# A change to a kernel

A Trainium2 kernel in Tile. Each change is traced through the code before it is run; then its result is given, and at the end why.

## The inputs

From the reference program:

~~~python
D_MODEL = 1024
BATCH = 1
SEQ = 256
DEPTH = 1
HEAD_DIM = 64
CONV_CH = 256
CONV_WIDTH = 31
N_Q_HEADS = 12
N_KV_HEADS = 4
Q_PER_KV = N_Q_HEADS // N_KV_HEADS
NSA_WIDTH = N_Q_HEADS * HEAD_DIM
MIX_WIDTH = CONV_CH + NSA_WIDTH
KV_WIDTH = N_KV_HEADS * HEAD_DIM
CMP_LEN = 32
CMP_STRIDE = 16
CMP_HIDDEN = 256
SEL_BLOCK = 64
SEL_TOPK = 8
WINDOW = 512
Q_BLOCK = 64
N_BRANCH = 3
FORCED_BONUS = 1000.0
D_FF = -(-8 * D_MODEL // (3 * 256)) * 256
IN_COLS = 2 * CONV_CH + NSA_WIDTH + 6 * KV_WIDTH + N_BRANCH * N_Q_HEADS
EPS = 1e-6
DEPTH_2 = 2
N_MIXERS = 2
N_RWKV_LAYERS = (DEPTH_2 + 1) // 2
N_DSA_LAYERS = DEPTH_2 // 2
N_META = 16
D_FF_2 = 2816
NORM_EPS = 1e-6
ROPE_DIM = HEAD_DIM // 4
ROPE_THETA = 500000.0
RWKV_HEADS = D_MODEL // HEAD_DIM
D_DECAY_LORA = 64
D_AAA_LORA = 64
D_GATE_LORA = 160
RWKV_LN_EPS = 64e-5
ATT_HEADS = D_MODEL // HEAD_DIM
ATT_KV_HEADS = 4
ATT_GROUP = ATT_HEADS // ATT_KV_HEADS
IDX_HEADS = 8
IDX_DIM = 64
TOPK_MAX = 256
Q_BLOCK_2 = 128
def setup_inputs(seed=0):
    out = dict(first_inputs(seed))
    for name, value in second_inputs(seed + 1).items():
        if name != "x":
            out[name + "_2"] = value
    return out
def setup_inputs(seed=0):
    import zlib
    import numpy as np
    out = dict(_drawn_inputs(seed))
    spreads = {}
    factors = {'conv_b': 3.152,
     'conv_ln_b': 4.774,
     'cmp_k_pe': 4.954,
     'rk_w1_2': 3.674,
     'rk_w2_2': 3.62,
     'rk_k_k_2': 3.376,
     'rk_lnx_g_2': 3.051,
     'rk_lnx_b_2': 2.901,
     'at_q_g_2': 8.0,
     'at_k_g_2': 8.0}
    for name, (base, spread) in spreads.items():
        noise = np.random.default_rng([zlib.crc32(name.encode()), seed]).standard_normal(out[name].shape)
        drawn = base * np.exp(spread * noise) if base else spread * noise
        out[name] = jnp.asarray(drawn.astype(out[name].dtype))
    for name, factor in factors.items():
        out[name] = (out[name] * factor).astype(out[name].dtype)
    return out
~~~

## The kernel

This version passes the check below. Parts that the changes do not touch are left out, as marked.

~~~python
import math
from contextlib import ExitStack
import numpy as np
import concourse.bass as bass
import concourse.tile as tile
from concourse import mybir
from concourse._compat import with_exitstack
F32 = mybir.dt.float32
F32R = mybir.dt.float32r
F16 = mybir.dt.float16
AF = mybir.ActivationFunctionType
OP = mybir.AluOpType
# ... lines 13 to 15 left out
SEQ = 256
# ... lines 17 to 23 left out
for _name, _w in [("attn_norm", 8), ("ffn_norm", 8), ("final_norm", 8),
# ... lines 25 to 27 left out
                  ("lnx_g", 8), ("lnx_b", 8), ("q_g", 1), ("k_g", 1),
# ... lines 29 to 34 left out
for _k, _group in enumerate([
        [("ident", 128), ("ones", 128), ("bones", 128)],
        [("dist", 384), ("cmpb", 360), ("slope", 180), ("qsl", 6)],
        [("smask", 128), ("reset", 272), ("comp", 128), ("mask4", 64), ("id2", 64), ("m8u", 64)],
        [("causal", 416), ("ropec", 272), ("ropes", 272), ("perm", 128), ("hones", 2)]]):
    _n = 0
    for _name, _w in _group:
        CST[_name] = (_k, _n, _w)
        _n += _w
    NCST.append(_n)
def alibi_slopes(n):
    def pow2(m):
        start = 2.0 ** (-8.0 / m)
        return [start ** (i + 1) for i in range(m)]
    c = 2 ** math.floor(math.log2(n))
    s = pow2(n) if c == n else pow2(c) + pow2(2 * c)[0::2][: n - c]
    return np.asarray(s, dtype=np.float32)
# ... lines 52 to 58 stand in the diff
        c[k][:, o:o + w] = v.reshape(128, w)
    put("ident", np.eye(128, dtype=np.float32))
    put("ones", np.ones((128, 128), np.float32))
    same = (p[:, None] // 64 == p[None, :] // 64).astype(np.float32)
    put("bones", same)
    dist = np.zeros((128, 384), np.float32)
    for off, qt, nk in ((0, 0, 128), (128, 1, 256)):
        d = (qt * 128 + p[:, None] - np.arange(nk)[None, :]).astype(np.float32)
        dist[:, off:off + nk] = np.where(d >= 0, d, np.float32(1e30))
    put("dist", dist)
    n = np.arange(15)
    cb = np.zeros((128, 2, 12, 15), np.float32)
    sl = np.zeros((128, 12, 15), np.float32)
    qsl = np.zeros((128, 6), np.float32)
    for qt in range(2):
        tq = qt * 128 + p
        dd = tq[:, None].astype(np.float32) - (n[None, :] * 16 + np.float32(15.5))
        ok = n[None, :] * 16 + 31 <= tq[:, None]
        for h in range(12):
            g, r = divmod(h, 3)
            b, t = g % 2, (g // 2) * 3 + r
            cb[:, qt, b * 6 + t] = np.where(ok, dd, np.float32(1e32))
# ... lines 81 to 85 left out
    ca = np.zeros((128, 416), np.float32)
# ... lines 87 to 89 left out
    inv = (np.float32(500000.0) ** (-np.arange(0, 16, 2, dtype=np.float32) / np.float32(16))).astype(np.float32)
    ang = np.arange(T2, dtype=np.float32)[None, :] * inv[:, None]
    rc = np.ones((128, T2), np.float32)
    rs = np.zeros((128, T2), np.float32)
    pm = np.zeros((128, 128), np.float32)
# ... lines 95 to 107 left out
    put("smask", np.where(t < 64, (s < t), (s <= t - 64)).astype(np.float32))
    m4 = np.zeros((128, 2, 2, 16), np.float32)
    for i in range(16):
        for b in (0, 32):
            m4[b + i, :, 0] = i < np.arange(16)
            m4[b + i, :, 1] = i <= np.arange(16)
    put("mask4", m4)
    q = np.arange(64)[None, :]
    put("id2", (p[:, None] % 64 == q).astype(np.float32))
    m8 = (p[:, None] % 64) // 8 == q // 8
    put("m8u", m8.astype(np.float32))
    r = np.ones((128, T2), np.float32)
    for c0, _ in CHUNKS:
        r[:, c0] = 0.0
    put("reset", r)
    cm = np.zeros((128, 8, 16), np.float32)
# ... lines 124 to 130 stand in the diff
@with_exitstack
def network(ctx: ExitStack, tc, A, out, phases, dbg_full):
    nc = tc.nc
    cons = ctx.enter_context(tc.tile_pool(name="cons", bufs=1))
    xp = ctx.enter_context(tc.tile_pool(name="xp", bufs=2))
    sm = ctx.enter_context(tc.tile_pool(name="sm", bufs=2))
    psp = ctx.enter_context(tc.tile_pool(name="psp", bufs=8, space=PSUM))
    H = cons.tile([128, 8, T2], F32, name="H")
    vec = cons.tile([128, NVEC], F32, name="vec")
    csts = {}
    def load_const(i, pool):
        csts[i] = pool.tile([128, NCST[i]], F32, name=f"cst{i}")
        nc.sync.dma_start(csts[i], A[f"cst{i}"])
# ... lines 144 to 146 left out
    epsr = cons.tile([128, 1], F32, name="epsr")
    nc.vector.memset(epsr, 64e-5)
    def V(name, i=0, n=1):
        o, w = VEC[name]
        return vec[:, o + i:o + i + n]
# ... lines 152 to 154 left out
    ident, ones, bones = C("ident"), C("ones"), C("bones")
    def ps_tile():
        return psp.tile([128, 512], F32, name="ps")
    def in_turn(items, every=1, lead=0):
        live, n = [], 0
        items = iter(items)
        more = True
        while more or live:
            if more and (n == 0 or (n >= lead and (n - lead) % every == 0)):
                g = next(items, None)
                more = g is not None
                if more:
                    live.extend(g if isinstance(g, tuple) else (g,))
            n += 1
            live = [g for g in live if next(g, live) is not live]
    W_ = {"n": 0, "raw": (2, 4)}
# ... lines 171 to 177 left out
    wp = [ctx.enter_context(tc.tile_pool(name="wp", bufs=3, reuse_waits="tile", side="right"))]
    def more_weights():
        W_["ctx"] = ExitStack()
        wp.append(W_["ctx"].enter_context(tc.tile_pool(name="wq", bufs=3, reuse_waits="tile", side="right")))
# ... lines 182 to 184 left out
    def weight_tiles(names=("raw", "whi", "wlo")):
        i = W_["n"] % len(wp)
        W_["n"] += 1
        return [wp[i].tile([128, 1024], F32 if name == "raw" else F32R, name=name,
                           bufs=W_["raw"][i] if name == "raw" else None) for name in names]
    def stream(src, parts=128):
        his, los = [], []
        for c in range(0, src.shape[-1], 1024):
            n = min(1024, src.shape[-1] - c)
            raw, hi, lo = (x[:parts, :n] for x in weight_tiles())
            nc.sync.dma_start(raw, src[:, c:c + n])
            split(hi, lo, raw)
            his.append(hi)
            los.append(lo)
        return Cols(his), Cols(los)
    def mm3(ps, whi, wlo, xhi, xlo, nk):
        for k in range(nk):
            nc.tensor.matmul(ps, whi(k), xhi(k), start=(k == 0), stop=False)
            nc.tensor.matmul(ps, whi(k), xlo(k), start=False, stop=False)
            nc.tensor.matmul(ps, wlo(k), xhi(k), start=False, stop=(k == nk - 1))
    def split(hi, lo, src):
        nc.scalar.activation(hi, src, AF.Copy)
        nc.vector.tensor_tensor(lo, src, hi.bitcast(F32), op=OP.subtract)
    class Stats:
# ... lines 209 to 215 left out
        def add(self, c, src, t, g=1.0):
            if c == 0:
                nc.scalar.activation(self.acc[:, t], src, AF.Square, scale=g)
            elif c < 7:
                sq = sm.tile([128, T2], F32, name="sq")[:, t]
# ... lines 221 to 250 left out
    class Prep:
        def __init__(self, g, t0, T):
            self.g, self.t0, self.T = g, t0, T
            self.xhi = xp.tile([128, 8, T2], F32R, name="xhi")
            self.xlo = xp.tile([128, 8, T2], F32R, name="xlo")
# ... lines 256 to 269 left out
    class FinalPrep:
        def __init__(self):
            self.T = T2
            self.xhi = xp.tile([128, 8, T2], F32R, name="xhi")
            self.xlo = xp.tile([128, 8, T2], F32R, name="xlo")
# ... lines 275 to 321 left out
    def add_out(o, ps, scale, t0, T, nxt):
        h = H[:, o, t0:t0 + T]
        nc.vector.scalar_tensor_tensor(h, ps, scale, h, op0=OP.mult, op1=OP.add)
        nxt.chunk(o)
    def project_out(w, kx, nxt, t0, T, ws=(), ahead=()):
        n = w.shape[0]
        cols = w.shape[2] // 8
        for u in range(n):
            hi, lo = ws[u] if u < len(ws) else stream(w[u])
            if u == n - 1:
                nxt.first = [stream(a) for a in ahead]
            for i in range(8 // n):
                ps = ps_tile()[:, :T]
                mm3(ps, lambda k: hi[:, k * cols + i * 128:k * cols + (i + 1) * 128],
                    lambda k: lo[:, k * cols + i * 128:k * cols + (i + 1) * 128],
                    lambda k: kx[k][0], lambda k: kx[k][1], len(kx))
                add_out(u * (8 // n) + i, ps, 1.0, t0, T, nxt)
    def ffn(prep, wgu, wd, scale, t0, mk_next):
        T = prep.T
        first = getattr(prep, "first", ())
        with tc.tile_pool(name="ffn", bufs=2, reuse_waits="tile") as fp:
# ... lines 343 to 362 left out
            nxt = mk_next()
# ... lines 364 to 370 left out
    def mixing1(prep, mk_next):
        T = SEQ
        with tc.tile_pool(name="m1", bufs=1, reuse_waits="tile") as mp, \
                tc.tile_pool(name="m1w", bufs=2, reuse_waits="tile") as wk:
# ... lines 375 to 380 left out
            gates = mp.tile([128, 2, 36], F32, name="gates")
# ... lines 382 to 404 left out
            def conv():
# ... lines 406 to 418 left out
                pm_ = ps_tile()[:, :T]
# ... lines 420 to 424 left out
                sq = wk.tile([128, 2, T], F32, name="csq", bufs=1)
# ... lines 426 to 462 left out
                w1 = [w.bitcast(F32) for i in range(2) for w in weight_tiles(("whi", "wlo"))]
# ... lines 464 to 495 left out
            def gate():
                ps = tile_z(*stream(A["wgate"]), 0, cols=36, m=36)
                yield
                gT = wk.tile([128, T], F32, name="kr")[:36]
                nc.vector.tensor_tensor(gT, ps, rs[:36], op=OP.mult)
                yield
                pg = ps_tile()[:, :72].rearrange("p (a b) -> p a b", a=2)
# ... lines 503 to 534 left out
            def cmp_branch(qt):
# ... lines 536 to 562 left out
                        w = xp.tile([128, 8, T2], F32R, name="xlo" if b else "xhi").bitcast(F32)
                        pcT.append(w[:15, :6, :T])
                for i in range(4):
                    pt = ps_tile()[:15, :384].rearrange("p (h q) -> p h q", h=3)
# ... lines 567 to 569 left out
            def head(t, b):
# ... lines 571 to 588 left out
                for qt in range(2):
                    for br in range(2):
                        nc.scalar.activation(sbs[qt][:, br], sbs[qt][:, br], AF.Exp, scale=-1.0,
                                             bias=st[:, 0, qt, br:br + 1], accum_out=st[:, 1, qt, br:br + 1])
# ... lines 593 to 634 left out
            nxt = mk_next()
# ... lines 636 to 638 left out
    def rwkv(prep, mk_next):
        T = T2
        with tc.tile_pool(name="rk", bufs=1, reuse_waits="tile") as rp, \
                tc.tile_pool(name="rkw", bufs=2, reuse_waits="tile") as wk:
            load_const(2, rp)
            kT = rp.tile([128, 8, T], F32, name="kT")
            kk = rp.tile([128, 8, T], F32, name="kk")
# ... lines 646 to 652 left out
            ws = [stream(A["wk"][j]) for j in range(6)]
            prep.finish()
            hn_ctx = ExitStack()
            hp = hn_ctx.enter_context(tc.tile_pool(name="rkh", bufs=2, reuse_waits="tile"))
# ... lines 657 to 659 left out
            def mixer(i, pool):
                nb = 1 if pool is hp else None
                xhi = pool.tile([128, 8, T], F32R, name="xhi", bufs=nb)
                xlo = pool.tile([128, 8, T], F32R, name="xlo", bufs=nb)
# ... lines 664 to 686 left out
            def lora(i, x, w):
# ... lines 688 to 690 left out
                split(wah[:, i], wal[:, i], tw)
            def lora2(j):
                w2 = rp.tile([64, 256], F32, name="w2")
                nc.sync.dma_start(w2, A["lora2"][j])
                w2h = rp.tile([64, 256], F32R, name="w2h", bufs=2)
                w2l = rp.tile([64, 256], F32R, name="w2l", bufs=2)
                split(w2h, w2l, w2)
                return w2h, w2l
            def glora(i, x):
                n = (128, 32)[i]
                ps = cols(stream(A["g1a" if i == 0 else "g1b"]), x, n, 0, n)
                tg = hp.tile([128, T], F32, name="tw", bufs=1)[:n]
                nc.scalar.activation(tg, ps, AF.Tanh, scale=0.5)
                nc.vector.tensor_scalar(tg, tg, 0.5, 0.5, op0=OP.mult, op1=OP.add)
                split(g1h[:n, i], g1l[:n, i], tg)
            pn = ps_tile()[:16, :T]
            comp = C("comp")
            sqs = []
            def key(j, ps):
                sq = hp.tile([128, T], F32, name="ksa", bufs=2)
                nc.scalar.activation(sq, ps, AF.Square, scale=V("k_k", j))
                nc.scalar.activation(kT[:, j], ps, AF.Copy)
                nc.scalar.activation(kk[:, j], ps, AF.Copy, scale=V("k_k", j))
                sqs.append(sq)
            def key_sum(j):
                nc.tensor.matmul(pn, comp[:, j * 16:(j + 1) * 16], sqs[j], start=(j == 0), stop=(j == 7))
            xk, chunk = mixer(2, xp)
            pss = [ps_tile()[:, :T] for j in range(4)]
            def shift(c):
                if c < 8:
                    nc.vector.scalar_tensor_tensor(hn[:, c, 1:], H[:, c], V("g01", c), prep.rs,
                                                   op0=OP.mult, op1=OP.mult)
                    eng = nc.gpsimd if c else nc.vector
                    eng.tensor_tensor(xx[:, c], hn[:, c, 0:T], hn[:, c, 1:], op=OP.subtract)
            with tc.manual_schedule(engines={mybir.EngineType.DVE}):
                shift(0)
                for c in range(8):
                    shift(c + 1)
                    chunk(c, nc.vector)
                    for j in range(4):
                        dense(pss[j], ws[j], xk, c, c + 1)
# ... lines 732 to 736 left out
            xw = mixed(1, xp)
            for j in range(4, 8):
                ps = cols(ws[j] if j < 6 else stream(A["wk"][j]), xk, 128)
                key_sum(j - 1)
                key(j, ps)
                if j == 5:
                    wl = stream(A["lora1"])
                    xa = mixed(4, hp)
            key_sum(7)
            rn = wk.tile([128, T], F32, name="ksq")[:16]
            nc.scalar.activation(rn, pn, AF.Sqrt)
            nc.vector.tensor_scalar(rn, rn, 1e-12, None, op0=OP.max)
            nc.vector.reciprocal(rn, rn)
            lora(0, xw, wl)
            xv = mixed(3, xp)
            lora(1, xa, wl)
            xg = mixed(5, hp)
            xr = mixed(0, xp)
            w2s = [lora2(0)]
# ... lines 756 to 775 stand in the diff
            A4 = rq.tile([128, 8, 2, 16], F32, name="A4")
            AR4 = rq.tile([128, 8, 2, 2, 16], F32, name="AR4")
            BK4 = rq.tile([128, 8, 2, 32], F32, name="BK4")
            V4 = rq.tile([128, 8, 16], F32, name="V4")
            ZF = rq.tile([128, 8, 2, 64], F32, name="ZF")
            nc.gpsimd.memset(AR4, 0.0)
            nc.gpsimd.memset(BK4, 0.0)
            sp_ = sctx.enter_context(tc.tile_pool(name="rks", bufs=2, reuse_waits="tile"))
            zs = []
            for i in range(4):
                z = sp_.tile([128, 2, 64], F32, name=f"Z{i}", bufs=1)
# ... lines 787 to 795 stand in the diff
                return ap[:, :256].rearrange("p (c t) -> p c t", c=4)
            def hsl(h):
                return slice(h * 64, (h + 1) * 64)
            def pair(j):
                w2h, w2l = w2s[j]
                ur = stream(A["wr"][j])
                sw, sa = full("sw"), full("sa")
                for i, s in enumerate((sw, sa)):
                    ps = ps_tile()[:, :T]
                    sl = slice(i * 128, (i + 1) * 128)
                    mm3(ps, lambda k: w2h[:, sl], lambda k: w2l[:, sl], lambda k: wah[:, i], lambda k: wal[:, i], 1)
                    nc.scalar.activation(s, ps, AF.Tanh, bias=half[:, i, j:j + 1], scale=0.5)
                kn, k_ = kk[:, j], kT[:, j]
# ... lines 809 to 811 left out
                for s in (sw, sa):
                    nc.vector.tensor_scalar(s, s, 0.5, 0.5, op0=OP.mult, op1=OP.add)
                lw, lp, W = full("lw"), full("lp"), full("W")
                nc.vector.tensor_tensor_scan(lw, C("reset"), sw, 0.0, op0=OP.mult, op1=OP.add)
                nc.gpsimd.tensor_tensor(lp, lw, sw, op=OP.subtract)
                yield
                dense(pr, ur, xr, 2, 4)
                wends = sp_.tile([128, 4], F32, name="wends", bufs=3)
                nc.scalar.activation(W, lw, AF.Exp, scale=ec)
                nc.scalar.activation(wends, lw[:, 63:256:64], AF.Exp, scale=ec)
                nc.scalar.activation(lp, lp, AF.Exp, scale=ec)
                Wi = lw
                nc.scalar.activation(Wi, lw, AF.Exp, scale=-ec)
                am = sw
                nc.vector.tensor_scalar(am, sa, 1.0, V("k_a", j), op0=OP.subtract, op1=OP.mult)
                pb = ps_tile()[:, :T]
                spread_to(pb, j, parts)
                nc.vector.tensor_tensor(kn, kn, pb, op=OP.mult)
                yield
                dense(pr, ur, xr, 4, 6)
                uv = stream(A["wv"][j])
                if j < 7:
                    w2s.append(lora2(j + 1))
                nc.vector.scalar_tensor_tensor(k_, am, 1.0, k_, op0=OP.add, op1=OP.mult)
# ... lines 836 to 838 left out
                AR = sp_.tile([128, 4, 2, 64], F32, name="AR", bufs=3)
                BK = sp_.tile([128, 4, 2, 64], F32, name="BK")
                nc.vector.scalar_tensor_tensor(AR[:, :, 0], c4(kn), -1.0, c4(lp), op0=OP.mult, op1=OP.mult)
                nc.vector.scalar_tensor_tensor(A4[:, j, 0], kn[:, 256:], -1.0, lp[:, 256:], op0=OP.mult,
# ... lines 843 to 849 left out
                nc.vector.tensor_tensor(A4[:, j, 1], pr[:, 256:], W[:, 256:], op=OP.mult)
                nc.vector.scalar_tensor_tensor(am, pr, V("r_k", j), k_, op0=OP.mult, op1=OP.mult)
                nc.gpsimd.tensor_tensor(BK4[:, j, 0, :16], kn[:, 256:], sa[:, 256:], op=OP.mult)
                nc.gpsimd.tensor_tensor(BK4[:, j, 1, :16], k_[:, 256:], Wi[:, 256:], op=OP.mult)
                yield
                dense(pv, uv, xv, 2, 4)
                GS = sp_.tile([128, 2, 4, 128], F32, name="GS", bufs=3)
                for h in range(2):
                    nc.gpsimd.tensor_copy(AR4[hsl(h), j, h], A4[hsl(h), j])
                    pg = ps_tile().rearrange("p (c t) -> p c t", c=4)
# ... lines 860 to 867 left out
                def values():
# ... lines 869 to 874 left out
                    pt = ps_tile()[:64, :]
# ... lines 876 to 882 left out
                pl = ps_tile()[:64, :].rearrange("p (h c t) -> p h c t", h=2, c=4)
# ... lines 884 to 898 left out
                pt = ps_tile()
# ... lines 900 to 917 left out
                px, pu = grid(), grid()
# ... lines 919 to 923 left out
                px = grid()
# ... lines 925 to 929 left out
                for step in range(3):
                    E = sp_.tile([128, 4, 64], F16, name="E")
                    pe = grid()
                    products(pe, (LI, X))
                    nc.vector.tensor_tensor(E, pe[:, 0], idc, op=OP.add)
                    yield
                    px = grid()
                    products(px, (Y, E), (E, Y))
                    nc.vector.tensor_tensor(XYf if step == 2 else XY, XY, px, op=OP.add)
                    yield
                Ef = sp_.tile([128, 4, 64], F32, name="Ef", bufs=1)
                XF = sp_.tile([64, 2, 4, 64], F32, name="XF", bufs=2)
                pe = grid()
                products(pe, (Lf, XYf[:, 0]))
                nc.vector.tensor_tensor(Ef, pe[:, 0], idc, op=OP.add)
                yield
                px = grid()
                products(px, (XYf[:, 1], Ef))
                for h in range(2):
                    nc.vector.tensor_tensor(XF[:, h], XYf[hsl(h), 0], px[hsl(h), 0], op=OP.add)
                yield
                Z = None
                for c in range(4):
                    prh = ps_tile()[:64, :128].rearrange("p (h i) -> p h i", h=2)
                    if c:
                        nc.tensor.matmul(prh, AR[:, c, 0], Z, start=True, stop=False)
                    for h in range(2):
                        nc.tensor.matmul(prh[:, h], GS[64:128, h, c, 0:64], SV[64:128, c, h], start=(c == 0),
                                         stop=(c == 0 or h == 1))
                    R = sp_.tile([64, 2, 64], F32, name="R")
                    nc.vector.tensor_copy(R, prh)
                    wend = wends[:, c:c + 1]
                    zn = ZF[:, j] if c == 3 else zs[2 * (j % 2) + c % 2]
                    if c:
                        zw = sp_.tile([128, 2, 64], F32, name="zw", bufs=1)
                        nc.scalar.activation(zw, Z, AF.Copy, scale=wend)
                    yield
                    psa = ps_tile()[:64, :128].rearrange("p (h i) -> p h i", h=2)
                    for h in range(2):
                        nc.tensor.matmul(psa[:, h], XF[:, h, c], R[:, h], start=True, stop=True)
                    nc.vector.tensor_copy(SV[0:64, c], psa)
# ... lines 971 to 974 left out
                    for h in range(2):
                        hs = hsl(h)
                        if c:
                            nc.vector.scalar_tensor_tensor(zn[hs, h], pz[hs], wend[hs], zw[hs, h],
                                                           op0=OP.mult, op1=OP.add)
                        else:
                            nc.vector.tensor_scalar(zn[hs, h], pz[hs], wend[hs], None, op0=OP.mult)
                    py = ps_tile()[:, :64]
                    if c:
                        nc.tensor.matmul(py, Z, AR[:, c, 1], start=True, stop=False)
                    for h in range(2):
                        nc.tensor.matmul(py[hsl(h)], SV[:, c, h], GS[:, h, c, 64:], start=(c == 0), stop=True)
                    nc.scalar.activation(kT[:, j, c * 64:(c + 1) * 64], py, AF.Copy)
                    Z = zn
                    yield
                done.append(j)
                y = kT[:, j, :256]
                pm_ = ps_tile()[:, :256]
                nc.tensor.matmul(pm_, bones, y, start=True, stop=True)
                nc.vector.scalar_tensor_tensor(y, pm_, -1.0 / 64, y, op0=OP.mult, op1=OP.add)
# ... lines 995 to 1036 stand in the diff
                    if lev < 2:
                        nc.scalar.activation(XU4[:, :, 16:], px[:, :, 16:], AF.Copy)
# ... lines 1039 to 1135 stand in the diff
        with tc.tile_pool(name="ds", bufs=1, reuse_waits="tile") as dp, \
                tc.tile_pool(name="dsw", bufs=2, reuse_waits="tile") as wk:
            load_const(3, dp)
            causal, rc, rsn, perm = C("causal"), C("ropec"), C("ropes"), C("perm")
            qi = dp.tile([128, 4, SEQ], F32, name="qi")
            ki = dp.tile([128, T], F32, name="ki")
            wi = dp.tile([128, 2, 8], F32, name="wi")
            kT = dp.tile([128, 2, T], F32, name="dk")
            qT = dp.tile([128, 8, SEQ], F32, name="dq")
            vtok = dp.tile([128, 3, 256], F32, name="dv")
            mask = dp.tile([128, 416], F32, name="dmask")
            qs = dp.tile([128, 2, 16], F32, name="qs")
            ngq = dp.tile([128, 1], F32, name="ngq")
            nc.vector.tensor_scalar(ngq, V("q_g"), -1.0, None, op0=OP.mult)
            ohi = dp.tile([128, 8, SEQ], F32R, name="dohi")
            olo = dp.tile([128, 8, SEQ], F32R, name="dolo")
            def tile_z(hi, lo, c0, stride, m, t0):
                ps = ps_tile()[:m, :T - t0]
                mm3(ps, lambda k: hi[:, k * stride + c0:k * stride + c0 + m],
                    lambda k: lo[:, k * stride + c0:k * stride + c0 + m],
                    lambda k: prep.xhi[:, k, t0:], lambda k: prep.xlo[:, k, t0:], 8)
                return ps
            def rope(dst, x, p, t0):
# ... lines 1159 to 1161 left out
                t1 = wk.tile([128, T], F32, name="rp")[:p, :n]
                nc.gpsimd.tensor_tensor(t1, x, rc[:p, t0:], op=OP.mult)
                t2 = wk.tile([128, T], F32, name="rq")[:p, :n]
                nc.vector.tensor_tensor(t2, pp, rsn[:p, t0:], op=OP.mult)
                nc.gpsimd.tensor_tensor(dst, t1, t2, op=OP.add)
            def index_keys():
                hi, lo = stream(A["dwi"])
                ps = tile_z(hi, lo, 0, 72, 72, 0)
                yield
                kw_ = wk.tile([72, T], F32, name="kiw", bufs=1)
# ... lines 1172 to 1176 left out
                for qt in range(2):
                    nc.tensor.transpose(pw[:, qt], kw_[64:72, META + qt * 128:META + (qt + 1) * 128],
                                        ident[64:72, 64:72])
                nc.vector.tensor_scalar(wi, pw, float(8 ** -0.5 * 64 ** -0.5), None, op0=OP.mult)
            units = {}
            def unit(name, t):
                if t % 2 == 0:
                    units[name] = stream(A[name][t // 2] if len(A[name].shape) == 3 else A[name])
                return units[name]
            def index_query(t):
# ... lines 1187 to 1189 left out
                x = wk.tile([128, SEQ], F32, name="x", bufs=3)
# ... lines 1191 to 1193 left out
            def select(qt):
# ... lines 1195 to 1198 left out
                sc = wk.tile([128, T], F32, name="isc")[:, :nk]
# ... lines 1200 to 1221 left out
            def key(i):
# ... lines 1223 to 1227 left out
                sq = wk.tile([128, T], F32, name="dsq")
# ... lines 1229 to 1254 left out
            def query(t):
# ... lines 1256 to 1262 left out
                sq = wk.tile([128, SEQ], F32, name="qsq")
# ... lines 1264 to 1276 left out
            def head(t, b):
# ... lines 1278 to 1291 left out
                for qt, (off, nk) in enumerate(qts):
                    nc.scalar.activation(sb[:, off:off + nk], sb[:, off:off + nk], AF.Exp, scale=-1.0,
                                         bias=st[:, qt:qt + 1], accum_out=st[:, 2 + qt:3 + qt])
# ... lines 1295 to 1332 left out
            nxt = mk_next()
# ... lines 1334 to 1353 left out
    if first:
        raw, whi, wlo = (Cols(x) for x in zip(weight_tiles(), weight_tiles()))
# ... lines 1356 to 1378 left out
def pack_cols(w, unit):
    k, n = w.shape
    return np.ascontiguousarray(w.reshape(k // 128, 128, n // unit, unit).transpose(2, 1, 0, 3)
                                .reshape(n // unit, 128, (k // 128) * unit))
def chan(v):
    return v.reshape(-1, 128).T
def pack(I):
    A = {}
    x, meta = I["x"][0], I["meta_2"]
    A["hx"] = np.ascontiguousarray(np.concatenate([meta, x], 0).T.reshape(8, 128, T2).transpose(1, 0, 2))
    vec = np.zeros((128, NVEC), np.float32)
# ... lines 1390 to 1398 left out
    put("conv_b", I["conv_b"][0].reshape(2, 128).T)
    put("ln_g", I["conv_ln_g"][0].reshape(2, 128).T)
    put("ln_b", I["conv_ln_b"][0].reshape(2, 128).T)
    put("conv_w", I["conv_w"][0].reshape(31, 2, 128).transpose(2, 1, 0).reshape(128, 62))
    put("mix", chan(I["rk_mix_2"][0]))
    for n, k in (("w0", "rk_w0_2"), ("a0", "rk_a0_2"), ("k_k", "rk_k_k_2"), ("k_a", "rk_k_a_2"),
                 ("lnx_g", "rk_lnx_g_2"), ("lnx_b", "rk_lnx_b_2")):
        put(n, chan(I[k][0]))
    put("r_k", chan(I["rk_r_k_2"][0].reshape(1024)))
    put("q_g", np.concatenate([I["at_q_g_2"][0]] * 2)[:, None])
    put("k_g", np.concatenate([I["at_k_g_2"][0]] * 2)[:, None])
    for n in "kv":
        put("pe_" + n, I[f"cmp_{n}_pe"][0].reshape(16, 128).T)
        w1 = I[f"cmp_{n}_w1"][0].reshape(16, 128, 256).transpose(1, 0, 2)
        A["w1" + n] = np.ascontiguousarray(w1.reshape(128, 4, 1024).transpose(1, 0, 2))
    w2k = I["cmp_k_w2"][0].reshape(2, 128, 64)
    put("w2k", np.concatenate([w2k, w2k], 2).transpose(1, 0, 2).reshape(128, 256))
    put("w2v", I["cmp_v_w2"][0].reshape(2, 128, 64).transpose(1, 0, 2).reshape(128, 128))
    A["vec"] = vec
    cst, A["esel"] = constants()
    for i, c in enumerate(cst):
        A[f"cst{i}"] = c
    w = I["w_in"][0]
    qcols = w[:, 512:1280].reshape(1024, 2, 2, 3, 64).transpose(0, 1, 3, 2, 4).reshape(1024, 768)
# ... lines 1423 to 1426 left out
    v2 = np.concatenate([vs, vw], 1).reshape(2, 4, 128, 512).transpose(0, 2, 1, 3).reshape(2, 128, 2048)
    A["win"] = np.ascontiguousarray(np.concatenate([np.stack(units), v2, pack_cols(qcols, 256)], 0))
    wg = w[:, 2816:2852].reshape(1024, 2, 2, 3, 3).transpose(0, 4, 2, 1, 3).reshape(1024, 36)
    A["wgate"] = pack_cols(wg, 36)[0]
    wo = I["w_out"][0]
    nsa = wo[256:].reshape(2, 2, 3, 64, 1024).transpose(0, 2, 1, 3, 4).reshape(768, 1024)
    A["wout"] = pack_cols(np.concatenate([wo[:256], nsa], 0), 256)
    f2i, f2o = I["ffn_w_in_2"], I["ffn_w_out_2"]
    gus = [I["w_gate_up"][0], f2i[0, 0], f2i[0, 1], f2i[1, 0], f2i[1, 1]]
    ds = [I["w_down"][0], f2o[0, 0], f2o[0, 1], f2o[1, 0], f2o[1, 1]]
    for i in range(5):
        A[f"wgu{i}"] = np.ascontiguousarray(
            gus[i].reshape(8, 128, 2, NF, 128).transpose(3, 1, 0, 2, 4).reshape(NF, 128, 2048))
# ... lines 1440 to 1445 stand in the diff
    l2 = np.stack([I["rk_w2_2"][0], I["rk_a2_2"][0]], 1).reshape(64, 2, 8, 128)
    A["lora2"] = np.ascontiguousarray(l2.transpose(2, 0, 1, 3).reshape(8, 64, 256))
    g2 = np.zeros((2, 128, 1024), np.float32)
    g2[0] = I["rk_g2_2"][0][:128]
    g2[1, :32] = I["rk_g2_2"][0][128:]
    A["g2"] = g2
    w = I["at_w_in_2"][0]
    q = w[:, :1024].reshape(1024, 2, 2, 4, 64).transpose(0, 1, 3, 2, 4).reshape(1024, 1024)
    A["dq"] = pack_cols(q, 256)
    A["dk"] = pack_cols(w[:, 1024:1280], 256)[0]
    A["dv"] = pack_cols(w[:, 1280:1536], 256)[0]
    A["dqi"] = pack_cols(w[:, 1536:2048], 256)
    A["dwi"] = pack_cols(w[:, 2048:2120], 72)[0]
    wo = I["at_w_o_2"][0].reshape(2, 2, 4, 64, 1024).transpose(0, 2, 1, 3, 4).reshape(1024, 1024)
    A["dwo"] = pack_cols(wo, 256)
    return A
def build(arrays, phases=(0, 8), dbg_full=False):
    import concourse.bacc as bacc
    nc = bacc.Bacc("TRN2", target_bir_lowering=False, num_devices=1)
    args = {n: nc.dram_tensor("in_" + n, a.shape, F32, kind="ExternalInput").ap() for n, a in arrays.items()}
# ... lines 1466 to 1469 left out
def kernel(**inputs):
    from concourse.bass_utils import run_bass_kernel_spmd
# ... lines 1472 to 1475 left out
    return np.ascontiguousarray(o.transpose(2, 1, 0).reshape(1, SEQ, D))
~~~

## The check

Each version is built for the chip and then run in the instruction-level simulator with its race detector on. The run must end, and the outputs must be finite and agree with the reference within bounds. A version can fail by a data race, a semaphore race, a deadlock, NaN or inf, wrong values, a read of memory that it has not written, or a refusal by the build. The simulator fills memory that was never written with NaN and refuses most reads of bytes that still belong to an earlier tile. Tile gives a tile its slot at its first write; tiles of one tag take their slots in the order in which the code first writes them, while other ready work may be reordered; a deadlock over slots is found when the kernel is built.

## Change 1, to the kernel above

~~~diff
--- before.py
+++ after.py
@@ -52,7 +52,7 @@
 SLOPES = alibi_slopes(12)
 def constants():
     c = [np.zeros((128, n), np.float32) for n in NCST]
-    e = np.zeros((16, 1024), np.float32)
+    e = np.zeros((48, 1024), np.float32)
     p = np.arange(128)
     def put(name, v):
         k, o, w = CST[name]
@@ -124,7 +124,7 @@
     for j in range(8):
         for h in range(2):
             cm[h * 64:(h + 1) * 64, j, 2 * j + h] = 1.0
-            e[2 * j + h, j * 128 + h * 64:j * 128 + (h + 1) * 64] = 1.0
+            e[2 * j + h::32, j * 128 + h * 64:j * 128 + (h + 1) * 64] = 1.0
     put("comp", cm)
     put("hones", same[:, ::64])
     return c, e
@@ -756,20 +756,21 @@
             for i in range(2):
                 glora(i, xg)
             def spread(x, p):
-                parts = p.tile([16, 2, T], F32R, name="parts", bufs=1)[:, :, :x.shape[-1]]
-                split(parts[:, 0], parts[:, 1], x)
+                parts = p.tile([48, T], F32R, name="parts", bufs=1)[:, :x.shape[-1]]
+                nc.gpsimd.memset(parts.bitcast(F32), 0.0)
+                nc.scalar.activation(parts[0:16], x, AF.Copy)
+                nc.vector.tensor_tensor(parts[32:48], x, parts[0:16].bitcast(F32), op=OP.subtract)
                 return parts
             def spread_to(ps, j, parts):
-                for i in range(2):
-                    nc.tensor.matmul(ps, esel[:, j * 128:(j + 1) * 128], parts[:, i], start=(i == 0), stop=(i == 1))
+                nc.tensor.matmul(ps, esel[:, j * 128:(j + 1) * 128], parts, start=True, stop=True)
             hn_ctx.close()
             fewer_weights()
             ec = -math.exp(-0.5)
             smask, mask4, id2, m8 = C("smask"), C("mask4"), C("id2"), C("m8u")
             sctx = ExitStack()
             rq = sctx.enter_context(tc.tile_pool(name="rq", bufs=1, reuse_waits="tile"))
-            esel = rq.tile([16, 1024], F32R, name="esel")
-            raw = weight_tiles(["raw"])[0][:16]
+            esel = rq.tile([48, 1024], F32R, name="esel")
+            raw = weight_tiles(["raw"])[0][:48]
             nc.sync.dma_start(raw, A["esel"])
             nc.scalar.activation(esel, raw, AF.Copy)
             parts = spread(rn, rp)
@@ -787,9 +788,8 @@
                 nc.gpsimd.memset(z, 0.0)
                 zs.append(z)
             nc.gpsimd.memset(ZF, 0.0)
-            pvr = ps_tile()[:16, :256]
-            pv4 = {}
-            done, summed = [], []
+            pvr = {}
+            done, summed, gated, normed = [], [], [], []
             def full(name):
                 return sp_.tile([128, T], F32, name=name)
             def c4(ap):
@@ -995,42 +995,43 @@
                 sq = wk.tile([128, T], F32, name="ksq")[:, :256]
                 nc.scalar.activation(sq, y, AF.Square)
                 yield
-                nc.tensor.matmul(pvr, comp[:, j * 16:(j + 1) * 16], sq, start=(j == 0), stop=(j == 7))
+                if j % 4 == 0:
+                    pvr[j // 4] = ps_tile()[:16, :256]
+                nc.tensor.matmul(pvr[j // 4], comp[:, j * 16:(j + 1) * 16], sq, start=(j % 4 == 0), stop=(j % 4 == 3))
                 summed.append(j)
-            def tail():
-                GS4 = rq.tile([64, 8, 64], F32, name="GS4")
+            def tail(g):
+                js = slice(4 * g, 4 * g + 4)
+                GS4 = rq.tile([64, 4, 64], F32, name="GS4")
                 GH = GS4.rearrange("p j (h x t) -> p (j h) x t", h=2, x=2)
-                XU4 = rq.tile([16, 16, 32], F32, name="XU4")
-                L4 = rq.tile([16, 16, 16], F32, name="L4")
-                SV4 = sp_.tile([128, 2, 4, 128], F32, name="GS", bufs=3)[:64].rearrange("p a b c -> p (a b c)")
+                XU4 = rq.tile([16, 8, 32], F32, name="XU4")
+                L4 = rq.tile([16, 8, 16], F32, name="L4")
+                SV4 = rq.tile([64, 8, 64], F32, name="SV4")
                 nc.gpsimd.memset(SV4, 0.0)
-                SV4 = SV4.rearrange("p (j i) -> p j i", j=16)
-                pg = ps_tile()[:64, :].rearrange("p (j x) -> p j x", j=8)
+                pg = ps_tile()[:64, :256].rearrange("p (j x) -> p j x", j=4)
+                for j in range(4):
+                    nc.tensor.matmul(pg[:, j], BK4[:, 4 * g + j], AR4[:, 4 * g + j], start=True, stop=True)
+                nc.vector.tensor_tensor(GS4, pg, mask4[:64, None, :].to_broadcast([64, 4, 64]), op=OP.mult)
+                pt = ps_tile()[:16, :]
+                for j in range(4):
+                    nc.tensor.transpose(pt[:, j * 128:(j + 1) * 128], V4[:, 4 * g + j], ident)
+                nc.scalar.activation(SV4[32:48], pt.rearrange("p (j i) -> p j i", j=8), AF.Copy)
+                yield
+                pl = ps_tile()[:16, :128].rearrange("p (j t) -> p j t", j=8)
                 for j in range(8):
-                    nc.tensor.matmul(pg[:, j], BK4[:, j], AR4[:, j], start=True, stop=True)
-                nc.vector.tensor_tensor(GS4, pg, mask4[:64, None, :].to_broadcast([64, 8, 64]), op=OP.mult)
-                for i in range(2):
-                    pt = ps_tile()[:16, :]
-                    for j in range(4):
-                        nc.tensor.transpose(pt[:, j * 128:(j + 1) * 128], V4[:, 4 * i + j], ident)
-                    nc.scalar.activation(SV4[32:48, 8 * i:8 * i + 8], pt.rearrange("p (j i) -> p j i", j=8), AF.Copy)
-                yield
-                pl = ps_tile()[:16, :256].rearrange("p (j t) -> p j t", j=16)
-                for j in range(16):
                     nc.tensor.transpose(pl[:, j], GH[0:16, j, 0], ident[:16, :16])
                 nc.scalar.activation(L4, pl, AF.Copy)
                 nc.gpsimd.tensor_copy(XU4[:, :, 16:], GH[0:16, :, 0])
                 nc.vector.tensor_tensor(XU4[:, :, 0:16], GH[0:16, :, 0],
-                                        ident[:16, None, :16].to_broadcast([16, 16, 16]), op=OP.add)
+                                        ident[:16, None, :16].to_broadcast([16, 8, 16]), op=OP.add)
                 yield
                 for lev in range(4):
                     a, b = (0 if lev else 16), (32 if lev < 2 else 16)
-                    px = ps_tile()[:16, :].rearrange("p (j t) -> p j t", j=16)
-                    for j in range(16):
+                    px = ps_tile()[:16, :256].rearrange("p (j t) -> p j t", j=8)
+                    for j in range(8):
                         nc.tensor.matmul(px[:, j, a:b], L4[:, j], XU4[:, j, a:b], start=True, stop=True)
                     if lev < 3:
-                        pl = ps_tile()[:16, :256].rearrange("p (j t) -> p j t", j=16)
-                        for j in range(16):
+                        pl = ps_tile()[:16, :128].rearrange("p (j t) -> p j t", j=8)
+                        for j in range(8):
                             nc.tensor.matmul(pl[:, j], XU4[:, j, 16:], L4[:, j], start=True, stop=True)
                     if lev:
                         nc.vector.tensor_tensor(XU4[:, :, 0:16], XU4[:, :, 0:16], px[:, :, 0:16], op=OP.add)
@@ -1039,97 +1040,121 @@
                     if lev < 3:
                         nc.vector.tensor_copy(L4, pl)
                     yield
-                while len(done) < 8:
+                while len(done) < 4 * g + 4:
                     yield
-                R4 = sp_.tile([128, 2, 4, 128], F32, name="GS", bufs=3)[:16].rearrange("p a b c -> p (a b c)")
-                R4 = R4.rearrange("p (j i) -> p j i", j=16)
-                for i in range(2):
-                    prh = ps_tile()[:16, :].rearrange("p (j i) -> p j i", j=8)
-                    for jj in range(4):
-                        j = 4 * i + jj
-                        nc.tensor.matmul(prh[:, 2 * jj:2 * jj + 2], A4[:, j, 0], ZF[:, j], start=True, stop=False)
-                        for h in range(2):
-                            nc.tensor.matmul(prh[:, 2 * jj + h], GH[32:64, 2 * j + h, 0], SV4[32:64, 2 * j + h],
-                                             start=False, stop=(h == 1))
-                    nc.vector.tensor_copy(R4[:, 8 * i:8 * i + 8], prh)
-                yield
-                for i in range(2):
-                    psa = ps_tile()[:16, :].rearrange("p (j i) -> p j i", j=8)
-                    for j in range(8):
-                        nc.tensor.matmul(psa[:, j], XU4[:, 8 * i + j, 0:16], R4[:, 8 * i + j], start=True, stop=True)
-                    nc.vector.tensor_copy(SV4[0:16, 8 * i:8 * i + 8], psa)
-                yield
-                py = ps_tile()[:, :128].rearrange("p (j t) -> p j t", j=8)
+                R4 = rq.tile([16, 8, 64], F32, name="R4")
+                prh = ps_tile()[:16, :].rearrange("p (j i) -> p j i", j=8)
+                for jj in range(4):
+                    nc.tensor.matmul(prh[:, 2 * jj:2 * jj + 2], A4[:, 4 * g + jj, 0], ZF[:, 4 * g + jj],
+                                     start=True, stop=False)
+                    for h in range(2):
+                        j = 2 * jj + h
+                        nc.tensor.matmul(prh[:, j], GH[32:64, j, 0], SV4[32:64, j], start=False, stop=(h == 1))
+                nc.vector.tensor_copy(R4, prh)
+                yield
+                psa = ps_tile()[:16, :].rearrange("p (j i) -> p j i", j=8)
                 for j in range(8):
-                    nc.tensor.matmul(py[:, j], ZF[:, j], A4[:, j, 1], start=True, stop=False)
+                    nc.tensor.matmul(psa[:, j], XU4[:, j, 0:16], R4[:, j], start=True, stop=True)
+                nc.vector.tensor_copy(SV4[0:16], psa)
+                yield
+                py = ps_tile()[:, :64].rearrange("p (j t) -> p j t", j=4)
+                for j in range(4):
+                    nc.tensor.matmul(py[:, j], ZF[:, 4 * g + j], A4[:, 4 * g + j, 1], start=True, stop=False)
                     for h in range(2):
                         nc.tensor.matmul(py[hsl(h), j], SV4[:, 2 * j + h], GH[:, 2 * j + h, 1], start=False, stop=True)
-                y4 = kT[:, :, 256:]
-                ys = sp_.tile([128, 8, 16], F32, name="ys", bufs=1)
+                ys = rq.tile([128, 4, 16], F32, name="ys")
                 nc.scalar.activation(ys, py, AF.Copy)
                 yield
-                pm_ = ps_tile()[:, :128].rearrange("p (j t) -> p j t", j=8)
+                y4 = kT[:, js, 256:]
+                pm_ = ps_tile()[:, :64].rearrange("p (j t) -> p j t", j=4)
                 nc.tensor.matmul(pm_, bones, ys, start=True, stop=True)
                 nc.vector.scalar_tensor_tensor(y4, pm_, -1.0 / 64, ys, op0=OP.mult, op1=OP.add)
                 nc.scalar.activation(ys, y4, AF.Square)
                 yield
-                pv4[0] = ps_tile()[:16, :16]
-                for j in range(8):
-                    nc.tensor.matmul(pv4[0], comp[:, j * 16:(j + 1) * 16], ys[:, j], start=(j == 0), stop=(j == 7))
+                pv4 = ps_tile()[:16, :16]
+                for j in range(4):
+                    jc = 4 * g + j
+                    nc.tensor.matmul(pv4, comp[:, jc * 16:(jc + 1) * 16], ys[:, j], start=(j == 0), stop=(j == 3))
+                parts = spread_norm(pv4, 16)
+                yield
+                pb = ps_tile()[:, :64].rearrange("p (j t) -> p j t", j=4)
+                for j in range(4):
+                    spread_to(pb[:, j], 4 * g + j, parts)
+                def each(name):
+                    return V(name, 4 * g, 4)[:, :, None].to_broadcast([128, 4, 16])
+                nc.vector.tensor_tensor(y4, y4, pb, op=OP.mult)
+                nc.vector.tensor_tensor(y4, y4, each("lnx_g"), op=OP.mult)
+                nc.vector.tensor_tensor(y4, y4, each("lnx_b"), op=OP.add)
+                nc.vector.tensor_tensor(y4, y4, kk[:, js, 256:], op=OP.add)
+                normed.append(g)
+            def spread_norm(ps, n):
+                rv = wk.tile([128, T], F32, name="ksq")[:16, :n]
+                nc.scalar.activation(rv, ps, AF.Sqrt, bias=epsr[:16], scale=1.0 / 64)
+                nc.vector.reciprocal(rv, rv)
+                return spread(rv, rq)
+            def norms(g):
+                while len(summed) < 4 * g + 4:
+                    yield
+                parts = spread_norm(pvr[g], 256)
+                yield
+                for j in range(4 * g, 4 * g + 4):
+                    pb = ps_tile()[:, :256]
+                    spread_to(pb, j, parts)
+                    y = kT[:, j, :256]
+                    nc.vector.tensor_tensor(y, y, pb, op=OP.mult)
+                    nc.scalar.activation(y, y, AF.Identity, scale=V("lnx_g", j), bias=V("lnx_b", j))
+                    nc.gpsimd.tensor_tensor(y, y, kk[:, j, :256], op=OP.add)
+                    yield
+                normed.append(g)
             def gates():
                 gw = [stream(A["g2"][i]) for i in range(2)]
                 n_of = (128, 32)
-                gT.append(xp.tile([128, 8, T], F32R, name="xhi").bitcast(F32))
+                gT = xp.tile([128, 8, T], F32R, name="xhi").bitcast(F32)
                 for j in range(8):
                     pg = ps_tile()[:, :T]
                     mm3(pg, lambda k: gw[k][0][:n_of[k], j * 128:(j + 1) * 128],
                         lambda k: gw[k][1][:n_of[k], j * 128:(j + 1) * 128],
                         lambda k: g1h[:n_of[k], k], lambda k: g1l[:n_of[k], k], 2)
-                    nc.scalar.activation(gT[0][:, j], pg, AF.Copy)
+                    nc.scalar.activation(gT[:, j], pg, AF.Copy)
+                    gated.append(gT[:, j])
                     yield
-            def spread_norm(ps, n):
-                rv = wk.tile([128, T], F32, name="ksq")[:16, :n]
-                nc.scalar.activation(rv, ps, AF.Sqrt, bias=epsr[:16], scale=1.0 / 64)
-                nc.vector.reciprocal(rv, rv)
-                return spread(rv, rp)
-            def norms():
-                while len(summed) < 8:
+            def outputs(g):
+                while normed.count(g) < 2 or len(gated) < 4 * g + 4:
                     yield
-                parts = spread_norm(pvr, 256)
-                for i, name in enumerate(("xhi", "xlo")):
-                    oT.append(xp.tile([128, 8, T], F32R, name=name))
-                yield
-                for j in range(8):
-                    pb = ps_tile()[:, :256]
-                    spread_to(pb, j, parts)
-                    yn = full("sw")[:, :256]
-                    nc.vector.tensor_tensor(yn, kT[:, j, :256], pb, op=OP.mult)
-                    nc.scalar.activation(yn, yn, AF.Identity, scale=V("lnx_g", j), bias=V("lnx_b", j))
-                    nc.gpsimd.tensor_tensor(yn, yn, kk[:, j, :256], op=OP.add)
-                    nc.vector.tensor_tensor(yn, yn, gT[0][:, j, :256], op=OP.mult)
-                    split(oT[0][:, j, :256], oT[1][:, j, :256], yn)
+                if g == 0:
+                    oT.extend(xp.tile([128, 8, T], F32R, name=name) for name in ("xhi", "xlo"))
+                for j in range(4 * g, 4 * g + 4):
+                    yn = wk.tile([128, T], F32, name="ksq")
+                    nc.vector.tensor_tensor(yn, kT[:, j], gated[j], op=OP.mult)
+                    split(oT[0][:, j], oT[1][:, j], yn)
                     yield
-            gT, oT = [], []
-            in_turn([pair(j) for j in range(8)] + [(tail(), gates(), norms())], every=9, lead=7)
-            parts = spread_norm(pv4[0], 16)
-            pb = ps_tile()[:, :128].rearrange("p (j t) -> p j t", j=8)
-            for j in range(8):
-                spread_to(pb[:, j], j, parts)
-            yn = sp_.tile([128, 8, 16], F32, name="ys", bufs=1)
-            def each(name):
-                return V(name, 0, 8)[:, :, None].to_broadcast([128, 8, 16])
-            nc.vector.tensor_tensor(yn, kT[:, :, 256:], pb, op=OP.mult)
-            nc.vector.tensor_tensor(yn, yn, each("lnx_g"), op=OP.mult)
-            nc.vector.tensor_tensor(yn, yn, each("lnx_b"), op=OP.add)
-            nc.vector.tensor_tensor(yn, yn, kk[:, :, 256:], op=OP.add)
-            nc.vector.tensor_tensor(yn, yn, gT[0][:, :, 256:], op=OP.mult)
-            ohi, olo = oT
-            split(ohi[:, :, 256:], olo[:, :, 256:], yn)
-            ws = [stream(A["wo"][j]) for j in range(3)]
+            def project(g, u, w, nxt=None):
+                for i in range(2):
+                    o = 2 * u + i
+                    ps = ps_tile()[:, :T]
+                    dense4 = [slice(i * 512 + k * 128, i * 512 + (k + 1) * 128) for k in range(4)]
+                    mm3(ps, lambda k: w[0][:, dense4[k]], lambda k: w[1][:, dense4[k]],
+                        lambda k: oT[0][:, 4 * g + k], lambda k: oT[1][:, 4 * g + k], 4)
+                    if nxt:
+                        add_out(o, ps, 1.0, 0, T, nxt)
+                    else:
+                        nc.vector.tensor_tensor(H[:, o], H[:, o], ps, op=OP.add)
+            def first_half():
+                yield from outputs(0)
+                for u in range(4):
+                    project(0, u, stream(A["wo"][0, u]))
+                    yield
+            oT = []
+            in_turn([pair(j) for j in range(6)] + [(pair(6), tail(0), norms(0)), pair(7)]
+                    + [(tail(1), gates(), norms(1), first_half())], every=9, lead=7)
+            for _ in outputs(1):
+                pass
+            ws = [stream(A["wo"][1, u]) for u in range(2)]
             sctx.close()
             more_weights()
             nxt = mk_next()
-            project_out(A["wo"], [(ohi[:, k], olo[:, k]) for k in range(8)], nxt, 0, T, ws)
+            for u in range(4):
+                project(1, u, ws[u] if u < 2 else stream(A["wo"][1, u]), nxt)
         return nxt
     def dsa(prep, mk_next):
         T = T2
@@ -1440,6 +1465,7 @@
         A[f"wd{i}"] = pack_cols(ds[i], 128)
     for n in "rkvo":
         A["w" + n] = pack_cols(I[f"rk_w_{n}_2"][0], 128)
+    A["wo"] = np.ascontiguousarray(A["wo"].reshape(4, 2, 128, 2, 512).transpose(3, 0, 2, 1, 4).reshape(2, 4, 128, 1024))
     A["lora1"] = pack_cols(np.concatenate([I["rk_w1_2"][0], I["rk_a1_2"][0]], 1), 128)[0]
     A["g1a"] = pack_cols(I["rk_g1_2"][0][:, :128], 128)[0]
     A["g1b"] = pack_cols(I["rk_g1_2"][0][:, 128:], 32)[0]
~~~

### Trace

1. The diff, hunk by hunk.
- Lines 52 and 124: `esel` grows to 48 rows, and `2 * j + h::32` sets rows r and r+32.
- Line 756: `parts` becomes one `[48, T]` F32R tile with `bufs=1`: memset, hi into rows 0:16, lo into rows 32:48. `spread_to` is one matmul with K=48.
- Line 787: `pvr` becomes a dict of PSUM tiles; lists `gated` and `normed` are added.
- Line 995: `pvr[j // 4]` sums four pairs. `tail(g)` handles half of the pairs, and `SV4` moves to `rq`.
- Line 1039: `R4` and `ys` move to `rq`. `tail` calls `spread_norm` itself, which now uses `rq`. `norms(g)`, `outputs(g)`, `project` and `first_half` are new or rewritten, and the `in_turn` list changes.
- Line 1440: `wo` is repacked to `(2, 4, 128, 1024)`.

2. Is the stacked `spread` numerically the same? `2 * j + h` is at most 15, so the stride gives rows r and r+32 (at most 47). Rows 16:32 of `esel` are zero, and rows 16:32 of `parts` are written by `memset(parts.bitcast(F32), 0.0)`, so they add 0 and not NaN. The product is hi + lo. In `tensor_tensor(parts[32:48], x, parts[0:16]...)` both SBUF inputs start at partition 0, which avoids the refusal that the Trainium skill, "VectorE: DVE Perf Modes", gives for inputs with different start partitions. On an F32 memset into an F32R matmul operand, the Trainium skill does not say; the verdict does not rest on it.

3. Is `wo` indexed rightly? `pack_cols` gives `[o, p, k*128+c]`. The reshape splits this into `(u, i, p, g, 512)` and the transpose gives `(g, u, p, i, 512)`. `project` reads `i * 512 + k * 128` with `o = 2 * u + i` against `oT[:, 4 * g + k]`. For g=1, u=3, i=1, k=3 that is columns 896:1024, output chunk 7, input chunk 7, which match. `nxt.chunk(o)` runs only in the second half, after both additions into `H`.

4. Are the PSUM groups sound? `pvr[0]` has start at j=0 and stop at j=3; `pvr[1]` has start at j=4 and stop at j=7. Each has its own tile. All 16 rows are written; the rows of the other half are 0, and `Sqrt` with `bias=epsr` keeps their reciprocal finite. In `prh` and `py`, each group finishes before the next `start=True` clears the bank's bits, so no partial sum is overwritten.

5. The schedule in rounds. With `every=9, lead=7`, items start at n = 0, 7, 16, 25, 34, 43; then `(pair(6), tail(0), norms(0))` at 52, `pair(7)` at 61, and `(tail(1), gates(), norms(1), first_half())` at 70. Within a round, generators run in list order: pair 7, tail, gates, norms, first_half. The printed yields of `pair` before `done.append(j)` number 3 + 6 + 2 + 8 = 19. Left-out lines can only add to this. So pair 7 appends to `done` in a round D ≥ 80, and to `summed` one yield later, in D+1.

6. `tail(1)` by rounds. Rounds 70 and 71 build `GS4` and `XU4`, rounds 72 to 75 run `lev` 0 to 3, and from round 76 it spins on `len(done) < 8`. Since D ≥ 80 and pair 7 runs first in the round, it resumes in D itself:
- D: `prh`, `R4`
- D+1: `psa`
- D+2: `py`
- D+3: `pm_`
- D+4: `pv4` and `parts = spread_norm(pv4, 16)`
- D+5: `pb = ps_tile()` and `spread_to(pb[:, j], 4 * g + j, parts)`

7. `norms(1)` by rounds. It resumes in D+1 with `spread_norm(pvr[1], 256)`, then runs `spread_to(pb, j, parts)` for j = 4, 5, 6, 7 in rounds D+2, D+3, D+4, D+5. Each trip takes a fresh `ps_tile()`.

8. Do the two `parts` tiles fit in one slot? Both come from `spread(rv, rq)`, that is `p.tile([48, T], F32R, name="parts", bufs=1)`: one pool, one tag, one slot. Call the tile of `norms` P1 (first written in D+1) and that of `tail` P2 (first written in D+4). The memset of P2 needs the slot, so it needs the release of P1, which follows its last reader, the j=7 matmul. That matmul is the first write of a `ps` tile written in code in round D+5, after the `pb` of `tail` in the same round, because `tail(1)` stands before `norms(1)` in the tuple. Tiles of the tag `ps` are first written in code order, so the j=7 tile follows the `pb` of `tail`. The first write of that `pb` is a matmul reading P2. The chain is: P2 waits for the release of P1, P1 for the j=7 matmul, that matmul for the `pb` of `tail`, and that `pb` for P2. Free banks do not help, since the order binds and not the count. The cycle holds for every D ≥ 76. The removed code had no such overlap: its second `spread_norm` came after `in_turn` had ended.

9. Does g=0 meet the same cycle earlier? Pair 3 finishes in D0 ≥ 44. `tail(0)` resumes in max(58, D0) and writes `pb` five rounds later; the last read in `norms(0)` is in max(52, D0+1) + 4. For D0 ≤ 57 that read precedes the `pb` of `tail`; for D0 ≥ 58 the cycle of step 8 appears here too. The left-out yields decide which, and the kind of failure is the same.

10. Other slots. Tag `ksq` (two slots): `sq`, `rv` and `yn` are each consumed within one round of being written, with readers that need no later tile of the tag. Tag `xhi` in `xp` (two slots): `gT` is written from round 70 and `oT[0]` from round 73 at the earliest, replacing `xr` and `xv`; the last `dense` calls of pair 7 on `xv` are in left-out lines. Weight tags have three slots: `gw` holds two through round 77, and the first `wo` stream takes the third. The single-slot tiles `GS4`, `XU4`, `L4`, `SV4`, `R4` and `ys` of `tail(0)` have their last readers inside `tail(0)`, whose inputs come from pairs 0 to 3 only.

11. First reads. `SV4` is zeroed whole before `SV4[32:64, j]` is read. `outputs(g)` reads all 272 columns of `kT[:, j]` only when `normed.count(g)` is 2, so both `norms` (columns :256) and `tail` (256:) have written them. The writes of `V4` are in left-out lines. Space in `rq` grows by a few KiB per partition, and the total cannot be formed.

12. Weighing. The arithmetic, the repacking and the PSUM flags close in steps 2 to 4 and 11. The cycle of step 8 follows from printed lines on every schedule and is a deadlock over slots, which is found at build time, before any simulated read or value. A refusal for space or for the F32R memset is possible but unsupported by the printed lines, so it ranks lower. The forecast is a deadlock between the single `parts` slot in `rq` and the order of the `ps` tiles.

Verdict before the run: it deadlocks (chance of passing: 17 in 100).

### Result

The version deadlocked.

~~~text
DeadlockException: Deadlock detected!
Tile parts_11411 (needed by I-11412, InstMemset from kernel.py::760) is waiting for a slot of tag 'parts' (without tag= or offset=, a tile's tag is its name) of pool 'rq' (bufs=1); all of that tag's slots are held by parts_11370.
Tile whi_11647 (needed by I-11650, InstActivation from kernel.py::206) is waiting for a slot of tag 'whi' (without tag= or offset=, a tile's tag is its name) of pool 'wp' (bufs=3); all of that tag's slots are held by whi_11451, whi_11457, whi_11591.
Tile raw_11791 (needed by I-11794, InstDMACopy from kernel.py::195) is waiting for a slot of tag 'raw' (without tag= or offset=, a tile's tag is its name) of pool 'wp' (bufs=2); all of that tag's slots are held by raw_11646, raw_11721.
Tile whi_11786 (needed by I-11789, InstActivation from kernel.py::206) is waiting for a slot of tag 'whi' (without tag= or offset=, a tile's tag is its name) of pool 'wq' (bufs=3); all of that tag's slots are held by whi_11547, whi_11641, whi_11716.
Tile raw_12065 (needed by I-12068, InstDMACopy from kernel.py::195) is waiting for a slot of tag 'raw' (without tag= or offset=, a tile's tag is its name) of pool 'wq' (bufs=4); all of that tag's slots are held by raw_11785, raw_11855, raw_11925, raw_11995.
If the tiles on a line above must be live at the same time, raise bufs= for their tag or give some of them another tag.
  line 1499, in kernel: nc = build(arrays)
  line 1493, in build: with tile.TileContext(nc) as tc:
~~~

## Trying a fix

Step 8 found this fault. parts_11411, whose memset is I-11412, is the tile of tail(1); parts_11370, which holds the only 'parts' slot of 'rq', is that of norms(1). The whi and raw waits follow behind. The two live tiles need separate slots; tags by width supply them.

~~~diff
--- before.py
+++ after.py
@@ -757,5 +757,5 @@
                 glora(i, xg)
             def spread(x, p):
-                parts = p.tile([48, T], F32R, name="parts", bufs=1)[:, :x.shape[-1]]
+                parts = p.tile([48, x.shape[-1]], F32R, name=f"parts{x.shape[-1]}", bufs=1)
                 nc.gpsimd.memset(parts.bitcast(F32), 0.0)
                 nc.scalar.activation(parts[0:16], x, AF.Copy)
~~~

In rq the norms halves now share parts256 and the tails share parts16, so tail(1) no longer waits for the j=7 read of norms(1). Each g=1 tile follows only its own g=0 tile, whose readers come much earlier. The two widths, 1024 and 64 bytes, sum to the old 1088 before padding, so space is a small risk. The larger one is what the deadlock hid: the F32 memset under an F32R matmul, a later slot cycle, or values. Chance of passing: 80 in 100.

The patched version passed the check.

The run confirms that separate slots for the two widths end the deadlock and that the memset and the other `rq` tiles raise no further objection; the patched version was not run on a chip. The patch cures the fault for the check, with no added order and no part of the change given up. The forecast's "come much earlier" rests partly on left-out lines of `pair`. The message does not name `g`, but its numbers point to g=1. From parts_11370 to parts_11411 there are 41 numbers, just what `norms(1)` and `tail(1)` create in rounds D+1 to D+4 when tiles and instructions are counted together. No number is left for the pairs that would still run between two tiles of g=0.

## Why change 1 failed

The rule is the check's: tiles of one tag are first written in the order in which the code writes them, and a slot frees only after the last use of the tile that holds it. The replaced code reused the tag `parts` too, but its last `spread_norm` came after `in_turn` had ended, so every reader of the earlier tile already stood ahead of it in the code.

On a chip. The build stops while the instructions are being ordered, so no program exists and nothing reaches a chip.

The trace in hindsight. Step 8 decided the case and holds. Step 10 is wrong in a detail: it gives the weight tags three slots, but `W_ = {"n": 0, "raw": (2, 4)}` sets the tag `raw` apart, and the message shows it with `bufs=2` in `wp` and `bufs=4` in `wq`. The count of 19 yields in step 5 recounts (3 + 6 + 2 + 8) and is a lower bound, since lines of `pair` are left out; step 9 and the `xv` reads in step 10 rest on such lines too. The patched version keeps the F32 memset of the F32R tile and the other `rq` tiles, so the doubts of steps 2 and 11 are settled for the build and simulator only.

To carry over. When a helper that allocates a `bufs=1` tile under a fixed name is called from two interleaved generators, list by round the first write and last read of each tile. If one tile's last read is issued after a reader of the next tile, check whether a shared tag such as `ps` orders them into a cycle.
